# A change to a kernel

A Trainium2 kernel in Tile for eight cores. Each change is traced through the code before it is run; then its result is given, and at the end why.

## The inputs

From the reference program:

~~~python
D_MODEL = 1024
BATCH = 1
SEQ = 1024
DEPTH = 2
HEAD_DIM = 64
N_A_LAYERS = DEPTH // 2
N_B_LAYERS = DEPTH - N_A_LAYERS
MEM_LEN = 256
MEM_HEADS = 4
MEM_W = MEM_HEADS * HEAD_DIM
CONV_W = D_MODEL - MEM_W
CONV_K = 31
NSA_HEADS = (D_MODEL - MEM_W) // HEAD_DIM
NSA_W = NSA_HEADS * HEAD_DIM
NSA_KV_GROUPS = 2
HEADS_PER_GROUP = NSA_HEADS // NSA_KV_GROUPS
CMP_L = 32
CMP_STRIDE = 16
CMP_HID = 256
SEL_L = 64
N_SEL = 16
WIN = 512
Q_BLOCK = 128
D_FF = 4 * D_MODEL
KV_W = 6 * NSA_KV_GROUPS * HEAD_DIM
A_IN_W = 2 * CONV_W + MEM_W
B_IN_W = NSA_W + MEM_W + 3 * NSA_HEADS
kernel_name = 'yoco_conformer_nsa_hybrid'
~~~

The reference program's inputs, by name, type and shape, before any split over the cores:

~~~text
x: bfloat16 [1, 1024, 1024]
mem: bfloat16 [1, 256, 1024]
norm_mix_g: bfloat16 [2, 1024]
norm_mlp_g: bfloat16 [2, 1024]
mem_norm_g: bfloat16 [1024]
w_mem_kv: bfloat16 [2, 1024, 512]
mem_q_norm_g: bfloat16 [2, 64]
mem_k_norm_g: bfloat16 [2, 64]
w_out: bfloat16 [2, 1024, 1024]
w_mlp_in: bfloat16 [2, 1024, 4096]
w_mlp_out: bfloat16 [2, 4096, 1024]
a_w_in: bfloat16 [1, 1024, 1792]
a_b_glu: bfloat16 [1, 1536]
a_dw: bfloat16 [1, 31, 768]
a_dw_b: bfloat16 [1, 768]
a_ln_g: bfloat16 [1, 768]
a_ln_b: bfloat16 [1, 768]
b_w_in: bfloat16 [1, 1024, 1060]
b_gate_b: bfloat16 [1, 36]
b_q_norm_g: bfloat16 [1, 64]
kv_norm_g: bfloat16 [1024]
w_kv: bfloat16 [1024, 768]
k_norm_g: bfloat16 [3, 64]
cmp_pe_k: bfloat16 [32, 64]
cmp_pe_v: bfloat16 [32, 64]
cmp_w1_k: bfloat16 [2048, 256]
cmp_w2_k: bfloat16 [256, 64]
cmp_w1_v: bfloat16 [2048, 256]
cmp_w2_v: bfloat16 [256, 64]
~~~

## The kernel

This version passes the check below. Parts that the changes do not touch are left out, as marked.

~~~python
import numpy as np
import ml_dtypes
from concourse import mybir
import concourse.bass as bass
F32 = mybir.dt.float32
BF = mybir.dt.bfloat16
F16 = mybir.dt.float16
I32 = mybir.dt.int32
AF = mybir.ActivationFunctionType
ALU = mybir.AluOpType
AX = mybir.AxisListType
ALL = [list(range(8))]
NEG = -1.0e30
# ... lines 14 to 16 left out
def _tables():
# ... lines 18 to 23 left out
    cm = np.where((n[None, :] * 16 + 31 <= t[:, None]) & (n[None, :] < 63), 0.0, NEG)
    cm = cm.reshape(8, 128, 64)
    cmt = np.zeros((8, 128, 128))
    cmt[:, :64, :] = cm.transpose(0, 2, 1)
    percore = np.concatenate([cm, cmt], axis=2)
# ... lines 29 to 42 left out
def kernel(tc, ins, outs):
    nc = tc.nc
    V, S, G, T = nc.vector, nc.scalar, nc.gpsimd, nc.tensor
# ... lines 46 to 53 left out
    with es:
        cp = es.enter_context(tc.sbuf_pool(name="cp", bufs=1))
        wk = es.enter_context(tc.sbuf_pool(name="wk", bufs=1))
        pp = es.enter_context(tc.psum_pool(name="pp", bufs=1))
        def big(shape=(128, 2, 512), dt=F32, name="pbig"):
            return pp.tile(list(shape), dt, tag="big", bufs=2, name=name)
        def small(shape=(128, 512), dt=F32, name="psm"):
            return pp.tile(list(shape), dt, tag="sm", bufs=3, name=name)
        def outp(shape=(128, 6, 65), dt=F32, name="po"):
            return pp.tile(list(shape), dt, tag="po", bufs=1, name=name)
# ... lines 64 to 67 left out
        pid = nc.sync.partition_id()
        E = mybir.EngineType
        es.enter_context(tc.manual_schedule(engines={E.PE, E.Activation, E.DVE, E.Pool, E.SP}))
        def drain(*gens):
            for g in gens:
                for _ in g:
                    pass
# ... lines 75 to 83 left out
        dw_rows = wk.tile([31, 768], BF, tag="q16", name="dw_rows")
# ... lines 85 to 95 left out
        dma(out=xm[:], in_=x[0, bass.ds(pid * 128, 128), :])
        xh = cp.tile([32, 1024], BF, tag="mixT", name="xh")
        dma(out=xh[:], in_=x[0, bass.ds((pid * 128 + 992) % 1024, 32), :])
# ... lines 99 to 113 left out
        dma(out=fl[:], in_=d_fl[bass.ds(pid, 1), :, :].rearrange("o p f -> (o p) f"))
# ... lines 115 to 120 left out
        dma(out=g_rows[32:33, :], in_=ins["k_norm_g"][1:3, :].rearrange("a d -> (a d)").unsqueeze(0))
# ... lines 122 to 128 left out
        awq = cp.tile([128, 8, 256], BF, tag="r4", bufs=3, name="awq")
        dma(out=awq[:], in_=a_w[:, :, 1536:1792])
        memx = cp.tile([128, 2, 1024], BF, tag="r4", bufs=3, name="memx")
# ... lines 132 to 137 left out
        def load_wmk(l):
            w = slot([128, 8, 512], BF, f"wmk{l}")
            dma(out=w[:], in_=ins["w_mem_kv"][l, :, :].rearrange("(k p) n -> p k n", p=128))
            wmk.append(w)
        load_wmk(0)
        aw = []
        for i in range(3):
# ... lines 145 to 147 left out
            aw.append(w)
        gate = [None]
        def touch(w):
            if gate[0] is not None:
                G.tensor_copy(w[0:1, 0, 0:1], gate[0])
        def load_wout(l):
            v = ins["w_out"][l, :, :].rearrange("(k p) n -> p k n", p=128)
            us = []
            for i in range(2):
                w = ring([128, 4, 1024], f"wo{l}_{i}")
                if i == 0:
                    touch(w)
                dma(out=w[:], in_=v[:, 4 * i : 4 * i + 4, :])
                us.append(w)
            return us
        def load_mlp(l):
            vi = ins["w_mlp_in"][l, :, :].rearrange("(k p) n -> p k n", p=128)
            vo = ins["w_mlp_out"][l, :, :].rearrange("(f p) n -> p f n", p=128)
            wi, wo = [], []
            for i in range(8):
                w = ring([128, 8, 512], f"wi{l}_{i}")
                dma(out=w[:], in_=vi[:, :, i * 512 : (i + 1) * 512])
                wi.append(w)
            for i in range(8):
                w = ring([128, 16, 256], f"wp{l}_{i}")
                dma(out=w[:], in_=vo[:, (i % 2) * 16 : (i % 2 + 1) * 16, (i // 2) * 256 : (i // 2 + 1) * 256])
                wo.append(w)
            return wi, wo
        wo0 = load_wout(0)
# ... lines 177 to 182 stand in the diff
            V.tensor_scalar(out=ve[0:p, 0:n], in0=src, scalar1=eps, scalar2=None, op0=ALU.add)
            G.tensor_tensor(out=dst, in0=ve[0:p, 0:n], in1=mhalf[0:p, :].to_broadcast([p, n]), op=ALU.pow)
        def sumsq(src, dst):
            p, n = src.shape
            jk = wk.tile([128, 1024], BF, tag="junk", bufs=2, name="jk")
            S.activation(jk[0:p, 0:n], src, AF.Square, scale=0.03125, accum_out=dst)
        def rms_of(ss):
            rs = wk.tile([128, 1], F32, tag="rs", bufs=4, name="rs")
            rsqrt(rs[0 : ss.shape[0], :], ss, 1e-6)
            return rs
        def sum_tile(n=1):
            return wk.tile([128, 4], F32, tag="ss", bufs=4, name="ss")
        def norm_split(src, rs, g, low, between=None):
            h32 = cp.tile([128, 1024], F32, tag="xres", bufs=2, name="h32")
            V.scalar_tensor_tensor(out=h32[:], in0=src, scalar=rs[:, :], in1=g[:, :], op0=ALU.mult, op1=ALU.mult)
            hi = wk.tile([128, 1024], F16, tag="h16", bufs=2, name="hi")
            S.copy(hi[:], h32[:])
            if between is not None:
                next(between)
# ... lines 202 to 208 stand in the diff
                sq = wk.tile([128, 4, 64], F32, tag="hsq", bufs=2, name="hsq")
            S.activation(view(sq[:, 0:nh, :]), src3, AF.Square, scale=0.125)
# ... lines 211 to 216 stand in the diff
            if gap is None and out_lo is None:
                V.tensor_tensor(out=(out3 if len(out3.shape) == len(src3.shape) else view(out3)), in0=src3, in1=view(rb), op=ALU.mult)
                yield
                return
            tmp = wk.tile([128, 4, 64], F32, tag="htmp", bufs=2, name="htmp")
            V.tensor_tensor(out=tmp[:, 0:nh, :], in0=src3, in1=rb, op=ALU.mult)
            if gap is not None:
                gbc = gap.unsqueeze(1).to_broadcast([128, nh, 64])
                dst = out3 if out_lo is None else tmp[:, 0:nh, :]
                V.tensor_tensor(out=dst, in0=tmp[:, 0:nh, :], in1=gbc, op=ALU.mult)
            if out_lo is not None:
                V.tensor_copy(out3, tmp[:, 0:nh, :])
                V.tensor_tensor(out=out_lo, in0=tmp[:, 0:nh, :], in1=out3, op=ALU.subtract)
            yield
        def normed(xin, rs):
            xn = wk.tile([128, 1024], F16, tag="h16", bufs=2, name="xn")
            V.tensor_scalar(out=xn[:, 0:512], in0=xin[:, 0:512], scalar1=rs[:], scalar2=None, op0=ALU.mult)
            S.activation(xn[:, 512:1024], xin[:, 512:1024], AF.Copy, scale=rs[:])
            pts = []
            for b in range(2):
                pt = small([128, 4, 128], F16, "ptn")
                for k in range(4):
                    T.transpose(pt[:, k, :], xn[:, (4 * b + k) * 128 : (4 * b + k + 1) * 128], id16)
                pts.append(pt)
            return pts
        def with_gain(pts, dst, gc):
            V.tensor_tensor(out=dst[:, 0:4, :], in0=pts[0][:], in1=gc[:, 0:4].unsqueeze(2).to_broadcast([128, 4, 128]), op=ALU.mult)
            for k in range(4):
                S.activation(dst[:, 4 + k, :], pts[1][:, k, :], AF.Copy, scale=gc[:, 4 + k : 5 + k])
        def transpose8(h, p):
            pt = small([128, 8, 128], F16, "ptr")
# ... lines 248 to 250 left out
        def warm(n):
            pw = big((128, 2, 512), F32, "pw")
            for _ in range(n):
                T.matmul(pw[:, 0, :], idb, cb[:, 0:512], start=True, stop=True, skip_group_check=True)
        km0 = cp.tile([128, 4, 256], F16, tag="km", name="km0")
        vm0 = cp.tile([128, 2, 4, 65], F16, tag="vm", name="vm0")
        kd0 = cp.tile([128, 4, 256], F16, tag="km0", name="kd0")
        qth = cp.tile([128, 4, 128], F16, tag="qtm", name="qth")
        G.memset(qth[64:128, :, :], 0.0)
        G.memset(km0[64:128, :, :], 0.0)
        G.memset(km0[64:65, :, :], 1.0)
        G.memset(vm0[:, :, :, 64:65], 1.0)
        dwt = small([128, 6, 32], BF, "dwt")
# ... lines 264 to 266 left out
        V.tensor_scalar(out=dwT[:], in0=dwt[:, :, 0:31], scalar1=0.5, scalar2=None, op0=ALU.mult)
        def build(j, eng, n):
            dg = dgs[j]
            for k0 in range(0, 31, n):
                m = min(n, 31 - k0)
                if eng is S:
                    for k in range(k0, k0 + m):
                        S.activation(dg[:, k, :], idb, AF.Copy, scale=dwT[:, j, k : k + 1])
                else:
                    eng.tensor_tensor(
                        out=dg[:, k0 : k0 + m, :],
                        in0=idb.unsqueeze(1).to_broadcast([128, m, 128]),
                        in1=dwT[:, j, k0 : k0 + m].unsqueeze(2).to_broadcast([128, m, 128]),
                        op=ALU.mult,
                    )
                yield
        bd = [build(0, V, 8), build(1, V, 8), build(2, S, 4), build(3, G, 8), build(4, G, 8), build(5, V, 8)]
# ... lines 284 to 292 left out
        h_m, h_ml = norm_split(xm[:], rs_m, gb["mix0"], G)
        h_h = wk.tile([128, 1024], F16, tag="h16", bufs=2, name="h_h")
        V.scalar_tensor_tensor(out=h_h[0:32, :], in0=xh[:], scalar=rs_h[0:32, :], in1=gb["mix0"][0:32, :], op0=ALU.mult, op1=ALU.mult)
# ... lines 296 to 299 left out
        S.copy(hT[:, 4:8, 32:160], pt[:, 4:8, :])
# ... lines 301 to 304 left out
        drain(bd[0])
        next(bd[3])
        next(bd[3])
        pvt = small([128, 256], BF, "pvt")
# ... lines 309 to 318 left out
        V.tensor_scalar(out=gk[:, 0:1], in0=gk[:, 0:1], scalar1=gk[:, 1:2], scalar2=0.125, op0=ALU.mult, op1=ALU.mult)
        for i in (2, 4):
            V.tensor_scalar(out=gk[0:64, i : i + 1], in0=gk[0:64, i : i + 1], scalar1=gk[0:64, i + 1 : i + 2], scalar2=0.125, op0=ALU.mult, op1=ALU.mult)
        bgh = cp.tile([128, 6], F32, name="bgh")
        V.tensor_scalar(out=bgh[:], in0=pv[:, 6:12], scalar1=0.5, scalar2=None, op0=ALU.mult)
        lnp = cp.tile([128, 12], F32, name="lnp")
        V.tensor_scalar(out=lnp[:], in0=pv[:, 18:30], scalar1=0.5, scalar2=None, op0=ALU.mult)
        mixT = cp.tile([128, 8, 128], F16, tag="mixT", name="mixT0")
        gm = cp.tile([128, 1, 64], F32, name="gm")
        V.tensor_tensor(out=gm[:], in0=gh[:, 0:1, :], in1=gh[:, 1:2, :], op=ALU.mult)
        V.tensor_scalar(out=gm[:], in0=gm[:], scalar1=0.125, scalar2=None, op0=ALU.mult)
        vT = cp.tile([128, 6, 160], F16, tag="v2", name="vT")
        pcv = big((128, 2, 512), F32, "pcv")
        pcf = pcv[:].rearrange("p a b -> p (a b)")
        bst = wk.tile([128, 3, 6], F32, tag="bst", name="bst")
        def proj(j):
            ub = small([128, 2, 160], F32, "ub")
# ... lines 336 to 339 left out
            S.activation(ua[:], ub[:, 0, :], AF.Identity, bias=pv[:, j : j + 1])
            th = wk.tile([128, 160], F32, tag="th", bufs=2, name="th")
            S.activation(th[:], ub[:, 1, :], AF.Tanh, bias=bgh[:, j : j + 1], scale=0.5)
            V.scalar_tensor_tensor(out=vT[:, j, :], in0=th[:], scalar=1.0, in1=ua[:], op0=ALU.add, op1=ALU.mult)
            V.tensor_scalar(out=vT[:, j, 0:32], in0=vT[:, j, 0:32], scalar1=fl[:, 0:1], scalar2=None, op0=ALU.mult)
        def conv(j):
            for k in range(31):
                T.matmul(pcf[:, j * 128 : (j + 1) * 128], vT[:, j, 2 + k : 130 + k], dgs[j][:, k, :], start=False, stop=(k == 30 and j in (3, 5)), skip_group_check=True)
            if j % 2 == 1:
                V.bn_stats(out=bst[:, j // 2, :], in_=pcf[:, (j - 1) * 128 : (j + 1) * 128])
        qts = [None, None]
        def mem_query():
            qm0 = wk.tile([128, 4, 2, 64], F16, tag="qm0", name="qm0")
            hn = headnorm(pq[:].rearrange("p (h d) -> p h d", h=4), 4, None, qm0[:, :, 0, :], qm0[:, :, 1, :])
            next(hn)
            yield
            drain(hn)
            yield
            pqt = small([128, 4, 128], F16, "pqt0")
            for h in range(4):
                T.transpose(pqt[:, h, :], qm0[:, h, :, :].rearrange("p a d -> p (a d)"), id16)
            qts[0] = qt0 = cp.tile([128, 4, 128], F16, name="qt0")
            V.tensor_copy(qt0[:], pqt[:])
            qts[1] = qth
            S.copy(qth[0:64, :, :], pqt[0:64, :, :])
            yield
        memT = cp.tile([128, 8, 256], F16, tag="r4", bufs=3, name="memT")
        memTl = cp.tile([128, 8, 256], F16, tag="r4", bufs=3, name="memTl")
        sa_ = sum_tile()
        rs_a = []
        for a in range(2):
            sumsq(memx[:, a, :], sa_[:, a : a + 1])
            rs_a.append(rms_of(sa_[:, a : a + 1]))
        next(bd[1])
        warm(4)
        pt = transpose8(h_ml, 128)
# ... lines 376 to 382 stand in the diff
        mq = mem_query()
        next(mq)
        for i, dst in enumerate((memT, memTl)):
            for a in range(2):
                pt = transpose8(pair[a][i], 128)
                V.tensor_copy(dst[:, 0:4, a * 128 : (a + 1) * 128], pt[:, 0:4, :])
                S.copy(dst[:, 4:8, a * 128 : (a + 1) * 128], pt[:, 4:8, :])
        next(mq)
        next(bd[3])
        next(bd[4])
        kvv = ins["w_kv"][:, :].rearrange("(k p) n -> p k n", p=128)
        bwv = ins["b_w_in"][0, :, :].rearrange("(k p) n -> p k n", p=128)
        wkvA = slot([128, 8, 512], BF, "wkvA")
        wkvB = cp.tile([128, 8, 256], BF, tag="r4", bufs=3, name="wkvB")
        wbs = [slot([128, 8, 512], BF, f"wb{i}") for i in range(2)]
        wbg = cp.tile([128, 8, 36], BF, name="wbg")
        dma(out=wkvA[:], in_=kvv[:, :, 256:768])
        dma(out=wkvB[:], in_=kvv[:, :, 0:256])
        for i in range(2):
# ... lines 402 to 406 left out
        dma(out=pc_t[:], in_=d_pc[bass.ds(pid, 1), :, :].rearrange("o p f -> (o p) f"))
        load_wmk(1)
        w1, w2 = [], []
        for nm_ in ("k", "v"):
            w = slot([128, 16, 256], BF, "w1" + nm_)
            dma(out=w[:], in_=ins["cmp_w1_" + nm_][:, :].rearrange("(k p) n -> p k n", p=128))
            w1.append(w)
            w = cp.tile([128, 2, 64], BF, name="w2" + nm_)
            dma(out=w[:], in_=ins["cmp_w2_" + nm_][:, :].rearrange("(k p) n -> p k n", p=128))
            w2.append(w)
# ... lines 417 to 420 left out
        def mem_kv0():
            knd = {}
            def first(a):
                pm = small([128, 512], F32, "pm")
                asl = slice(a * 128, (a + 1) * 128)
                for k in range(8):
                    T.matmul(pm[:], memT[:, k, asl], wmk[0][:, k, :], start=(k == 0), stop=False, skip_group_check=True)
                for k in range(8):
                    T.matmul(pm[:, 0:256], memTl[:, k, asl], wmk[0][:, k, 0:256], start=False, stop=(k == 7), skip_group_check=True)
                kn = wk.tile([128, 4, 3, 64], F16, tag="kn0", bufs=1, name="kn0")
                hn = headnorm(pm[:, 0:256].rearrange("p (h d) -> p h d", h=4), 4, gm[:, 0, :], kn[:, :, 0, :], kn[:, :, 2, :])
                next(hn)
                S.copy(vm0[:, a, :, 0:64], pm[:, 256:512].rearrange("p (h d) -> p h d", h=4))
                knd[a] = (kn, hn)
            def second(a):
                kn, hn = knd[a]
                drain(hn)
                V.tensor_copy(kn[:, :, 1, :], kn[:, :, 0, :])
            def third(a):
                kn = knd[a][0]
                asl = slice(a * 128, (a + 1) * 128)
                pk = small([128, 2, 4, 128], F16, "pk")
                for h in range(4):
                    T.transpose(pk[:, 0, h, :], kn[:, h, 0:2, :].rearrange("p a d -> p (a d)"), id16)
                    T.transpose(pk[0:64, 1, h, :], kn[:, h, 2, :], id16)
                V.tensor_copy(kd0[:, :, asl], pk[:, 0, :, :])
                S.copy(km0[0:64, :, asl], pk[0:64, 1, :, :])
            for f, a in ((first, 0), (second, 0), (first, 1), (third, 0), (second, 1), (third, 1)):
                f(a)
                yield
            Kmem.append((kd0, km0))
            Vmem.append(vm0)
        def mem_kv1(km, vm):
            kn = wk.tile([128, 8, 64], F16, tag="kn", bufs=1, name="kn")
            pm = big((128, 2, 512), F32, "pm1")
            for a, k0, k1 in ((0, 0, 8), (1, 0, 2), (1, 2, 8)):
                for k in range(k0, k1):
                    T.matmul(pm[:, a, :], memT[:, k, a * 128 : (a + 1) * 128], wmk[1][:, k, :], start=(k == 0), stop=(k == 7))
                if k1 < 8:
                    yield
            yield
            sq = cp.tile([128, 8, 64], F32, tag="r4", bufs=3, name="hsqm")
# ... lines 463 to 471 stand in the diff
                    T.transpose(pk[0:64, h, :], kn[:, 4 * a + h, :], id16)
                S.activation(km[0:64, :, a * 128 : (a + 1) * 128], pk[0:64, :, :], AF.Copy, scale=gk[0:64, 4:5])
                yield
        def query_copy(qt, h0, nh):
            qa = wk.tile([128, 6, 128], F16, tag="qa", bufs=2, name="qa")
            G.tensor_copy(qa[:, 0:nh, :], qt[:, h0 : h0 + nh, :])
            return qa
        def with_max(qa, nh, m):
            nm = wk.tile([128, 6], F16, tag="nm", bufs=3, name="nm")
            V.tensor_scalar(out=nm[:, 0:nh], in0=m[:, 0:nh], scalar1=PAD, scalar2=-1.0, op0=ALU.max, op1=ALU.mult)
            per = (nh + 1) // 2
            for b in range(2):
                pr = small([128, 512], F32, "pr")
                for i in range(per):
                    T.matmul(pr[64:65, i * 128 : (i + 1) * 128], nm[:, b * per + i : b * per + i + 1], id16, start=True, stop=True)
                S.copy(qa[64:65, b * per : (b + 1) * per, :].rearrange("p h q -> p (h q)"), pr[64:65, 0 : per * 128])
            return per
        def weighted(nh, qa, per, tiles, k_of, v_of, mask_of, np_, done, out=outp):
            po = out()
            pts = []
            def scores(kt):
                st = big((128, 2, 512), F32, "st")
                mk = mask_of(kt)
                for b in range(2):
                    o = st[0:np_, b, 0 : per * 128]
                    k_of(kt, b, o, qa, mk is None)
                    if mk is not None:
                        T.matmul(o, idb[0:np_, 0:np_], mk.unsqueeze(1).to_broadcast([np_, per, 128]), start=False, stop=True)
                pt = wk.tile([128, 2, 384], F16, tag="pt", bufs=3, name="pt")
                S.activation(pt[0:np_, :, 0 : per * 128], st[0:np_, :, 0 : per * 128], AF.Exp)
                pts.append(pt)
            def values(kt):
                for h in range(nh):
# ... lines 505 to 522 left out
        def recip_sum(po, nh):
            rc = wk.tile([128, 6], F32, tag="rc", bufs=3, name="rc")
            V.tensor_scalar(out=rc[:, 0:nh], in0=po[:, 0:nh, 64], scalar1=1e-30, scalar2=None, op0=ALU.max)
            V.reciprocal(out=rc[:, 0:nh], in_=rc[:, 0:nh])
            return rc
        def mem_attention(l, qts, out3):
# ... lines 529 to 531 left out
            for b in range(2):
                pm = small([128, 2, 256], F32, "pms")
                for h in range(2):
                    for i, (kt_, q) in enumerate(pairs):
                        T.matmul(pm[:, h, :], q[:, 2 * b + h, :], kt_[:, 2 * b + h, :], start=(i == 0), stop=(i == last))
                V.tensor_reduce(out=m[:, 2 * b : 2 * b + 2], in_=pm[:], axis=AX.X, op=ALU.max)
# ... lines 538 to 546 left out
            def done(po):
                rc = recip_sum(po, 4)
                V.tensor_tensor(out=out3, in0=po[:, 0:4, 0:64], in1=rc[:, 0:4].unsqueeze(2).to_broadcast([128, 4, 64]), op=ALU.mult)
            yield from weighted(4, qa, per, 2, k_of, lambda kt, h: Vmem[l][:, kt, h, :], lambda kt: None, 128, done)
        def mem_branch0():
# ... lines 552 to 554 left out
            ptm = small([128, 2, 128], F16, "ptm")
# ... lines 556 to 559 left out
        mb = mem_branch0()
# ... lines 561 to 567 left out
        next(mb)
# ... lines 569 to 571 left out
        next(mb)
        next(bd[4])
        next(mb)
# ... lines 575 to 577 left out
        next(mb)
        next(bd[4])
        proj(5)
        next(bd[2])
        next(mb)
        for b, (c0, c1) in enumerate(((0, 512), (512, 768))):
            T.matmul(pcf[:, c0:c1], onesb[0:1, :], dwb[:, c0:c1], start=True, stop=False, skip_group_check=True)
        next(bd[5])
        conv(0)
        drain(bd[2])
        next(mb)
        conv(1)
        next(bd[5])
        next(mb)
        conv(2)
        next(bd[5])
        next(mb)
        conv(3)
        next(mb)
        conv(4)
# ... lines 598 to 614 stand in the diff
        for i in (0, 1):
            for j in range(3):
                c = 3 * i + j
                T.transpose(pyt[i][:, j, :], yn[:, c * 128 : (c + 1) * 128], id16)
        for j in range(3):
            V.tensor_scalar(out=yy[:, j, :], in0=pyt[0][:, j, :], scalar1=lnp[:, j : j + 1], scalar2=lnp[:, 6 + j : 7 + j], op0=ALU.mult, op1=ALU.add)
        for j in range(3, 6):
            S.activation(yy[:, j, :], pyt[1][:, j - 3, :], AF.Identity, bias=lnp[:, 6 + j : 7 + j], scale=lnp[:, j : j + 1])
        for i in range(2):
            sl = slice(3 * i, 3 * i + 3)
            S.activation(ty[:, sl, :], yy[:, sl, :], AF.Tanh)
            V.scalar_tensor_tensor(out=mixT[:, sl, :], in0=ty[:, sl, :], scalar=1.0, in1=yy[:, sl, :], op0=ALU.add, op1=ALU.mult)
        def out_proj(wo, xin, xo, early, late):
            ss = sum_tile()
            px = big((128, 2, 512), F32, "px")
            def mm(b, k, first, last):
                mT, kk_ = k
                T.matmul(px[:, b, :], mT, wo[kk_ // 4][:, kk_ % 4, b * 512 : (b + 1) * 512], start=first, stop=last)
            for n, k in enumerate(early):
                for b in range(2):
# ... lines 635 to 645 left out
        warm(4)
# ... lines 647 to 649 left out
        def mlp(l, xin, rs, g, wi, wo, finish, between, chunks):
            hm = cp.tile([128, 8, 128], F16, tag="hTt", bufs=2, name="hm")
            warm(8)
            with_gain(normed(xin, rs), hm, g)
            hid = cp.tile([128, 32, 128], F16, tag="hk", name=f"hid{l}")
            for u in range(8):
                ph = small([128, 4, 128], F32, "ph")
# ... lines 657 to 661 left out
                V.tensor_tensor(out=hid[:, 4 * u : 4 * u + 4, :], in0=r_[:], in1=r_[:], op=ALU.mult)
            between()
            for c, (c0, c1) in enumerate(chunks):
                px = small([128, 256], F32, "pmo")
                q = c0 // 256
                for f in range(32):
                    T.matmul(px[:, 0 : c1 - c0], hid[:, f, :], wo[2 * q + f // 16][:, f % 16, c0 - q * 256 : c1 - q * 256], start=(f == 0), stop=(f == 31))
                finish(c, slice(c0, c1), px[:, 0 : c1 - c0])
# ... lines 670 to 676 left out
        Kg = slot([128, 15, 256], F16, "Kg")
        Vg = slot([128, 15, 256], F16, "Vg")
        Vs = cp.tile([128, 8, 2, 65], F16, tag="v2", name="Vs")
        Vw = cp.tile([128, 5, 2, 65], F16, name="Vw")
# ... lines 681 to 683 left out
        vm1 = cp.tile([128, 2, 4, 65], F16, tag="vm", name="vm1")
        def fills():
            G.memset(km1[64:128, :, :], 0.0)
            G.memset(km1[64:65, :, :], 1.0)
            G.memset(vm1[:, :, :, 64:65], 1.0)
            for t in (qtm1, qt1):
                G.memset(t[64:128, :, :], 0.0)
                G.memset(t[64:66, :, :], 1.0)
                G.memset(t[64:65, :, :], 0.0)
            G.memset(Vs[:, :, :, 64:65], 1.0)
            G.memset(Vw[:, :, :, 64:65], 1.0)
            G.memset(Vc[:, :, 64:65], 1.0)
            G.memset(Kc[64:128, :, :], 0.0)
            G.memset(Kc[64:65, :, :], 1.0)
        def between0():
            fills()
            for t in (Kg, Vg):
                G.memset(t[:, 0:7, :], 0.0)
        mlp(0, x1[:], rs_1, gT[:, 0, :], mlp0[0], mlp0[1], fin0, between0, [(256 * c, 256 * c + 256) for c in range(4)])
        mk1 = mem_kv1(km1, vm1)
        next(mk1)
        Ka = cp.tile([128, 4, 1024], F16, tag="hk", name="Ka")
        for i in range(4):
            dma(out=Ka[64:128, i, :], in_=d_kr[bass.ds(pid, 1), :, :].rearrange("o p f -> (o p) f"))
        s2s = sum_tile()
        V.tensor_reduce(out=s2s[:, 0:1], in_=s2_[:], axis=AX.X, op=ALU.add)
        rs_x = rms_of(s2s[:, 0:1])
        hkT = cp.tile([128, 8, 128], F16, tag="hTt", bufs=2, name="hkT")
        hqT = cp.tile([128, 8, 128], F16, tag="hTt", bufs=2, name="hqT")
        pts = normed(x2[:], rs_x)
        next(mk1)
        with_gain(pts, hkT, gT[:, 2, :])
        with_gain(pts, hqT, gT[:, 3, :])
        next(mk1)
        Cg = cp.tile([128, 8, 256], F16, tag="r4", bufs=3, name="Cg")
        with tc.collective(replica_groups=ALL, shared_outs=[Kg[:, 7:15, :], Cg[:], Vg[:, 7:15, :]], sems=3) as cc:
            pkv = small([128, 512], F32, "pkv")
            for k in range(8):
                T.matmul(pkv[:], hkT[:, k, :], wkvA[:, k, :], start=(k == 0), stop=(k == 7))
            kk = wk.tile([128, 2, 2, 64], F16, tag="kk", name="kk")
            hn = headnorm(pkv[:].rearrange("p (a b d) -> p a b d", a=2, d=64)[:, :, 0:2, :], 4, None, kk[:].rearrange("p g a d -> p a g d"))
            next(hn)
            vsend = wk.tile([128, 256], F16, tag="vsend", bufs=3, name="vsend")
            S.copy(vsend[:].rearrange("p (a d) -> p a d", a=2), pkv[:].rearrange("p (a b d) -> p a b d", a=2, b=2)[:, :, 1, :])
            pu = [outp([128, 512], F32, "pu0")]
            for k in range(8):
                T.matmul(pu[0][:], hqT[:, k, :], wbs[0][:, k, :], start=(k == 0), stop=(k == 7))
            pkc_ = small([128, 256], F32, "pkc_")
# ... lines 732 to 741 stand in the diff
            ksend = wk.tile([128, 2, 128], F16, tag="ksend", name="ksend")
            V.tensor_scalar(out=ksend[:], in0=pk[:], scalar1=gk[:, 0:1], scalar2=None, op0=ALU.mult)
            pcs = small([128, 4, 64], F32, "pcs")
            for i in range(4):
                for p in range(2):
                    T.matmul(pcs[64 * p : 64 * p + 64, i, :], csend0[:, i * 64 : (i + 1) * 64], par16[:, p * 64 : (p + 1) * 64], start=True, stop=True)
            csend = wk.tile([128, 4, 64], F16, tag="vsend", bufs=3, name="csend")
            V.tensor_copy(csend[:], pcs[:])
            for (dst, src), r in zip(
                ((Kg[:, 7:15, :], ksend[:].rearrange("p i t -> p (i t)")), (Cg[:], csend[:].rearrange("p i t -> p (i t)")), (Vg[:, 7:15, :], vsend[:])),
                cc.sems,
            ):
# ... lines 754 to 772 stand in the diff
            for h in range(n):
                T.transpose(pt[0:64, h, :], q16[:, c0 + h, :], id16)
            if c0 == 12:
                S.copy(qtm1[0:64, :, :], pt[0:64, 0:4, :])
            elif c0 == 0:
                V.tensor_copy(qt1[0:64, 0:6, :], pt[0:64, 0:6, :])
            else:
# ... lines 780 to 785 stand in the diff
        peT = cp.tile([128, 2, 16], BF, name="peT")
        S.copy(peT[:], ppe[:])
        hb_c = cp.tile([128, 4], F32, name="hb_c")
        phb = small([128, 4], F32, "phb")
        for it in range(4):
# ... lines 791 to 797 stand in the diff
            for k in range(8):
                T.matmul(pg[:], hqT[:, k, :], wbg[:, k, :], start=(k == 0), stop=(k == 7))
            gf = gates[:].rearrange("p h b -> p (h b)")
            V.tensor_tensor(out=gf, in0=pg[:], in1=gateb[:], op=ALU.add)
            yield
            q_t(6)
            yield
            q_t(12)
            S.activation(gf, gf, AF.Tanh, scale=0.5)
# ... lines 807 to 819 stand in the diff
            if br is not None:
                V.tensor_tensor(out=rc[:, 0:n], in0=rc[:, 0:n], in1=gates[:, g * 6 : g * 6 + 6, br], op=ALU.mult)
            return rc[:, 0:n].unsqueeze(2).to_broadcast([128, n, 64])
# ... lines 823 to 829 stand in the diff
            else:
                tmp = wk.tile([128, 6, 64], F32, tag="ctmp", bufs=1, name="ctmp")
                G.tensor_tensor(out=tmp[:], in0=ps[:, 0:n, 0:64], in1=bc, op=ALU.mult)
                G.tensor_tensor(out=dst, in0=dst, in1=tmp[:], op=ALU.add)
        def combine_last(po, g, br):
            bc = gated_sums(po, 6, g, br)
            tmp = wk.tile([128, 6, 64], F32, tag="ctmp", bufs=1, name="ctmp")
            V.tensor_tensor(out=tmp[:], in0=po[:, :, 0:64], in1=bc, op=ALU.mult)
            V.tensor_tensor(out=mix1[:, g * 384 : g * 384 + 384].rearrange("p (h d) -> p h d", d=64), in0=acc[:, g * 6 : g * 6 + 6, :], in1=tmp[:], op=ALU.add)
        class Stage:
            ready = False
            def prepare(self):
                if self.qa_tag == "qa":
                    self.qa = wk.tile([128, 6, 128], F16, tag="qa", bufs=2, name="qa")
                else:
                    self.qa = cp.tile([128, 6, 128], F16, tag=self.qa_tag, bufs=2, name="qa")
                G.tensor_copy(self.qa[:, 0 : self.nh, :], self.qt[:, self.h0 : self.h0 + self.nh, :])
            def shift(self):
                nh, per = self.nh, self.nh // 2
                if self.m2 is not None:
# ... lines 850 to 852 left out
                V.tensor_scalar(out=nm[:, 0:nh], in0=self.m[:, 0:nh], scalar1=PAD, scalar2=-1.0, op0=ALU.max, op1=ALU.mult)
                yield
                for b in range(2):
                    pr = small([128, 512], F32, "pr")
                    for i in range(per):
                        T.matmul(pr[64:65, i * 128 : (i + 1) * 128], nm[:, b * per + i : b * per + i + 1], id16, start=True, stop=True)
                    (V.tensor_copy if b == 1 and self is slc0 else S.copy)(self.qa[64:65, b * per : (b + 1) * per, :].rearrange("p h q -> p (h q)"), pr[64:65, 0 : per * 128])
                self.ready = True
                yield
            def scores(self, kt):
                per, np_ = self.nh // 2, self.np_
                st = big((128, 2, 512), F32, "st")
                mk = self.mask_of(kt)
                for b in range(2):
                    o = st[0:np_, b, 0 : per * 128]
                    self.keys(kt, b, o, mk is None)
                    if mk is not None:
                        T.matmul(o, idb[0:np_, 0:np_], mk.unsqueeze(1).to_broadcast([np_, per, 128]), start=False, stop=True)
# ... lines 871 to 873 left out
            def values(self, kt, pt):
                per = self.nh // 2
                if kt == 0:
                    self.po = outp()
                for h in range(self.nh):
# ... lines 879 to 888 left out
        class Branch(Stage):
            nh, np_, qt = 6, 128, qt1
# ... lines 891 to 894 left out
            def maxima(self):
                half = self.nk // 2
                for h in range(6):
                    for i in range(2):
                        o = i * half
                        pf = small([128, 512], F32, "ps1")
                        ms_ = [(c - o, mk) for c, mk in self.mask if o <= c < o + half]
                        T.matmul(pf[:, 0:half], qt1[:, self.h0 + h, :], Ka[:, self.kidx, self.koff + o : self.koff + o + half], start=True, stop=not ms_, skip_group_check=True)
# ... lines 903 to 906 left out
            def keys(self, kt, b, o, stop):
                T.matmul(o, Ka[:, self.kidx, self.koff + kt * 128 : self.koff + (kt + 1) * 128], self.qa[:, b * 3 : b * 3 + 3, :], start=True, stop=stop)
        class Compressed(Stage):
            nh, np_, tiles, qt, m2 = 6, 64, 1, qt1, None
# ... lines 911 to 913 left out
            def maxima(self):
                self.m = wk.tile([128, 6], F32, tag="m6", bufs=3, name="m6")
                ps = small([128, 6, 64], F32, "psc")
                T.matmul(ps[:], idb, pc_t[:, 0:64].unsqueeze(1).to_broadcast([128, 6, 64]), start=True, stop=False, skip_group_check=True)
                for h in range(6):
                    T.matmul(ps[:, h, :], qt1[:, self.h0 + h, :], Kc[:, self.g, :], start=False, stop=(h == 5), skip_group_check=True)
                V.tensor_reduce(out=self.m[:], in_=ps[:], axis=AX.X, op=ALU.max)
# ... lines 921 to 927 left out
        class Memory(Stage):
            nh, np_, tiles, qt, h0, m2 = 4, 128, 2, qtm1, 0, None
            def __init__(self, finish, qa_tag):
                self.__dict__.update(locals())
            def maxima(self):
                self.m = wk.tile([128, 6], F32, tag="m6", bufs=3, name="m6")
                for b in range(2):
                    pm = small([128, 2, 256], F32, "pms")
                    for h in range(2):
                        T.matmul(pm[:, h, :], qtm1[:, 2 * b + h, :], km1[:, 2 * b + h, :], start=True, stop=True)
                    V.tensor_reduce(out=self.m[:, 2 * b : 2 * b + 2], in_=pm[:], axis=AX.X, op=ALU.max)
# ... lines 939 to 946 left out
        def branch_end(n, g, br, first, out=None):
            return lambda po: combine(po, n, g, br, first, out)
        def slc_stage(g, tag):
            return Branch(g, 1024, 0, g, ((896, caus),), lambda kt, h: Vs[:, kt, g, :], lambda kt: causT if kt == 7 else None, branch_end(6, g, 1, g == 0), tag)
        def win_stage(g, finish, tag):
            return Branch(g, 640, 384, 2 + g, ((0, far), (512, caus)), lambda kt, h: Vw[:, kt, g, :], lambda kt: {0: farT, 4: causT}.get(kt), finish, tag)
# ... lines 953 to 956 left out
        def compress():
            C2 = cp.tile([128, 4, 520], F16, tag="r4", bufs=3, name="C2")
            G.memset(C2[:, :, 512:520], 0.0)
            yield
            for i in range(4):
                (V.tensor_copy if i < 2 else S.copy)(C2[:, i, 0:512].rearrange("p (r t) -> p r t", t=64), Cg[:, :, i * 64 : (i + 1) * 64])
            uu2 = cp.tile([128, 2, 4, 128], F32, tag="r4", bufs=3, name="uu2")
# ... lines 964 to 966 left out
            def hidden(i):
                for t in range(2):
                    it = i * 2 + t
                    ph = small([128, 128], F32, "phid")
# ... lines 971 to 975 left out
                    S.activation(uu[:, it, :], ph[:, 0:128], AF.Identity, bias=hb_c[:, it : it + 1])
                    S.activation(u2[:, it, :], uu[:, it, :], AF.Square)
            def gelu(i):
                sl = slice(2 * i, 2 * i + 2)
                V.scalar_tensor_tensor(out=u2[:, sl, :], in0=u2[:, sl, :], scalar=1.0 / 0.044715, in1=uu[:, sl, :], op0=ALU.add, op1=ALU.mult)
                yield
                S.activation(u2[:, sl, :], u2[:, sl, :], AF.Tanh, scale=0.7978845608028654 * 0.044715)
                yield
                V.scalar_tensor_tensor(out=ge[:, sl, :], in0=u2[:, sl, :], scalar=1.0, in1=uu[:, sl, :], op0=ALU.add, op1=ALU.mult)
                yield
            def keys_end():
                yield from gelu(0)
                pkc = small([128, 64], F32, "pkc")
# ... lines 989 to 991 left out
                V.tensor_scalar(out=kc_raw[:, 0, :], in0=pkc[:], scalar1=0.5, scalar2=None, op0=ALU.mult)
                kc16 = wk.tile([128, 1, 64], F16, tag="kc16", name="kc16")
                hn = headnorm(kc_raw[:], 1, None, kc16[:])
                next(hn)
                yield
                drain(hn)
                yield
                pkt = small([128, 128], F16, "pkt")
                T.transpose(pkt[0:64, :], kc16[:, 0, :], id16)
                V.tensor_scalar(out=Kc[0:64, :, :], in0=pkt[0:64, :].rearrange("p (g n) -> p g n", g=2), scalar1=gk[0:64, 2:3], scalar2=None, op0=ALU.mult)
                yield
            def values_end():
                yield from gelu(1)
                pvc = small([64, 2, 64], F32, "pvc")
# ... lines 1006 to 1008 left out
                S.activation(Vc[:, :, 0:64], pvc[:], AF.Copy, scale=0.5)
                yield
            yield from hidden(0)
            ke = keys_end()
            for _ in hidden(1):
                next(ke, None)
                yield
            ve_ = values_end()
            for _ in ke:
                next(ve_, None)
                yield
            yield from ve_
        def mixed(a, b, n=1):
            for _ in a:
                for _ in range(n):
                    next(b, None)
                yield
        def chain(*gens):
            for g in gens:
                yield from g
# ... lines 1029 to 1036 stand in the diff
            for _ in range(n):
                next(g, None)
                yield
        def second():
            yield
# ... lines 1042 to 1068 stand in the diff
        )
        seq = [(st, kt) for st in (slc0, mem1, win0, cmp0, cmp1, slc1, win1) for kt in range(st.tiles)]
        rates = [2.4] * 25 + [0] * 5
        pts, owed = [], 0.0
        for n, (st, kt) in enumerate(seq):
            while not st.ready:
                next(side)
            pts.append(st.scores(kt))
            owed += rates[n]
            while owed >= 1.0:
                owed -= 1.0
                next(side, None)
            if n >= 2:
                seq[n - 2][0].values(seq[n - 2][1], pts[n - 2])
        drain(side)
        mixT1 = cp.tile([128, 8, 128], F16, tag="mixT", name="mixT1")
        x3 = cp.tile([128, 1024], F32, tag="xres", bufs=2, name="x3")
        def transposed(ks):
            pt = small([128, 8, 128], F16, "ptr")
            for i, k in enumerate(ks):
                T.transpose(pt[:, i, :], mix1[:, k * 128 : (k + 1) * 128], id16)
            return pt
        S.copy(mix1[:, 0:384], acc[:, 0:6, :].rearrange("p h d -> p (h d)"))
        pt = transposed((0, 1, 2, 6, 7))
        S.copy(mixT1[:, 0:3, :], pt[:, 0:3, :])
        S.copy(mixT1[:, 6:8, :], pt[:, 3:5, :])
# ... lines 1095 to 1104 left out
        def between1():
            for i in range(2):
                fins.append(slot([128, 2, 8, 256], BF, f"fin{i}"))
            views = []
            for c0, c1 in chunks:
                q = c0 // 256
                views.append(fins[q // 2][:, q % 2, :, c0 - q * 256 : c1 - q * 256])
            cc1.append(views)
            cc1.append(es.enter_context(tc.collective(replica_groups=ALL, shared_outs=[f[:] for f in fins], sems=len(chunks))))
# ... lines 1114 to 1122 left out
~~~

## The check

Each version is built for the chip and then run in the instruction-level simulator with its race detector on. The run must end, and the outputs must be finite and agree with the reference within bounds. A version can fail by a data race, a semaphore race, a deadlock, NaN or inf, wrong values, a read of memory that it has not written, or a refusal by the build. The simulator fills memory that was never written with NaN and refuses most reads of bytes that still belong to an earlier tile. Tile gives a tile its slot at its first write; tiles of one tag take their slots in the order in which the code first writes them, while other ready work may be reordered; a deadlock over slots is found when the kernel is built.

## Change 1, to the kernel above

~~~diff
--- before.py
+++ after.py
@@ -177,6 +177,8 @@
         mlp0 = load_mlp(0)
         mhalf = cp.tile([128, 1], F32, name="mhalf")
         V.memset(mhalf[:], -0.5)
+        ones_f = cp.tile([128, 1], F32, name="ones_f")
+        V.memset(ones_f[:], 1.0)
         def rsqrt(dst, src, eps):
             p, n = src.shape
             ve = wk.tile([128, 16], F32, tag="ve", bufs=2, name="ve")
@@ -202,7 +204,7 @@
             lo = wk.tile([128, 1024], F16, tag="junk", bufs=2, name="lo")
             low.tensor_tensor(out=lo[:], in0=h32[:], in1=hi[:], op=ALU.subtract)
             return hi, lo
-        def headnorm(src3, nh, gap, out3, out_lo=None, sq=None):
+        def headnorm(src3, nh, gap, out3, out_lo=None, sq=None, split=False):
             fold = len(src3.shape) == 4
             view = (lambda t: t.rearrange("p (a b) d -> p a b d", a=src3.shape[1])) if fold else (lambda t: t)
             if sq is None:
@@ -211,6 +213,8 @@
             ss = wk.tile([128, 16], F32, tag="hss", bufs=2, name="hss")
             V.tensor_reduce(out=ss[:, 0:nh], in_=sq[:, 0:nh, :], axis=AX.X, op=ALU.add)
             rs = wk.tile([128, 16], F32, tag="hrs", bufs=3, name="hrs")
+            if split:
+                yield
             rsqrt(rs[:, 0:nh], ss[:, 0:nh], 1e-6)
             yield
             rb = rs[:, 0:nh].unsqueeze(2).to_broadcast([128, nh, 64])
@@ -376,7 +380,7 @@
         S.copy(hTl[:], pt[:])
         pair = [norm_split(memx[:, a, :], rs_a[a], gb["mem"], V if a else G, bd[1] if a else None) for a in range(2)]
         warm(4)
-        pq = small([128, 256], F32, "pq")
+        pq = outp([128, 256], F32, "pq")
         for k in range(8):
             T.matmul(pq[:], hT[:, k, 32:160], awq[:, k, :], start=(k == 0), stop=False)
             T.matmul(pq[:], hTl[:, k, :], awq[:, k, :], start=False, stop=(k == 7))
@@ -463,9 +467,10 @@
             hn = headnorm(pm[:, :, 0:256].rearrange("p a (h d) -> p a h d", h=4), 8, None, kn[:], None, sq[:])
             next(hn)
             yield
+            S.copy(vm[:, :, :, 0:64], pm[:, :, 256:512].rearrange("p a (h d) -> p a h d", h=4))
+            yield
             drain(hn)
             yield
-            S.copy(vm[:, :, :, 0:64], pm[:, :, 256:512].rearrange("p a (h d) -> p a h d", h=4))
             for a in range(2):
                 pk = small([128, 4, 128], F16, "pk")
                 for h in range(4):
@@ -598,17 +603,14 @@
         next(mb)
         next(mb)
         conv(5)
-        drain(mb)
         mv_ = wk.tile([128, 2], F32, tag="mv", name="mv_")
         warm(9)
         V.bn_aggr(out=mv_[:], in_=bst[:].rearrange("p a b -> p (a b)"))
         rl = wk.tile([128, 1], F32, tag="rl", name="rl")
         rsqrt(rl[:], mv_[:, 1:2], 1e-5)
-        nb = wk.tile([128, 1], F32, tag="nb", name="nb")
-        V.scalar_tensor_tensor(out=nb[:], in0=mv_[:, 0:1], scalar=-1.0, in1=rl[:], op0=ALU.mult, op1=ALU.mult)
+        drain(mb)
         yn = wk.tile([128, 768], F16, tag="h16", bufs=2, name="yn")
-        V.tensor_scalar(out=yn[:, 0:512], in0=pcf[:, 0:512], scalar1=mv_[:, 0:1], scalar2=rl[:], op0=ALU.subtract, op1=ALU.mult)
-        S.activation(yn[:, 512:768], pcf[:, 512:768], AF.Identity, bias=nb[:], scale=rl[:])
+        V.tensor_scalar(out=yn[:], in0=pcf[:, 0:768], scalar1=mv_[:, 0:1], scalar2=rl[:], op0=ALU.subtract, op1=ALU.mult)
         yy = wk.tile([128, 6, 128], F16, tag="yy", bufs=1, name="yy")
         ty = wk.tile([128, 6, 128], F16, tag="ty", bufs=1, name="ty")
         pyt = [small([128, 3, 128], F16, f"pyt{i}") for i in range(2)]
@@ -732,10 +734,15 @@
             for k in range(8):
                 T.matmul(pkc_[:], hkT[:, k, :], wkvB[:, k, :], start=(k == 0), stop=(k == 7))
             drain(hn)
+            def q_norm(b, c0, n):
+                return headnorm(pu[b][:, c0 : c0 + n * 64].rearrange("p (h d) -> p h d", d=64), n, None, q16[:, 8 * b + c0 // 64 : 8 * b + c0 // 64 + n, :], None, hsq[:, b, :, :], split=True)
+            q16 = wk.tile([128, 16, 64], F16, tag="q16", name="q16")
+            hsq = cp.tile([128, 2, 8, 64], F32, tag="r4", bufs=3, name="hsq8")
+            q0 = q_norm(0, 0, 6)
+            next(q0)
+            next(mk1)
             csend0 = wk.tile([128, 256], F16, tag="vsend", bufs=3, name="csend0")
             S.copy(csend0[:], pkc_[:])
-            q16 = wk.tile([128, 16, 64], F16, tag="q16", name="q16")
-            hsq = cp.tile([128, 2, 8, 64], F32, tag="r4", bufs=3, name="hsq8")
             pk = small([128, 2, 128], F16, "pk1")
             for g in range(2):
                 T.transpose(pk[:, g, :], kk[:, g, :, :].rearrange("p a d -> p (a d)"), id16)
@@ -754,19 +761,13 @@
                 inc = cc.remote_dma_broadcast_einops(dst, src, remote_sem=r, repeat="R p f -> S p R f")
                 cc.wait_inc(r, inc, acquire=[dst])
         gate[0] = Vg[0:1, 7, 0:1]
-        def q_norm(b, c0, n):
-            return headnorm(pu[b][:, c0 : c0 + n * 64].rearrange("p (h d) -> p h d", d=64), n, None, q16[:, 8 * b + c0 // 64 : 8 * b + c0 // 64 + n, :], None, hsq[:, b, :, :])
-        q0 = q_norm(0, 0, 6)
         next(q0)
         next(mk1)
-        pu.append(small([128, 512], F32, "pu1"))
+        pu.append(big((128, 2, 512), F32, "pu1")[:, 0, :])
         for k in range(8):
             T.matmul(pu[1][:], hqT[:, k, :], wbs[1][:, k, :], start=(k == 0), stop=(k == 7))
         gate[0] = Cg[0:1, 0, 0:1]
         drain(q0)
-        q1 = [q_norm(0, 384, 2), q_norm(1, 0, 8)]
-        for g in q1:
-            next(g)
         def q_t(c0):
             n = 4 if c0 == 12 else 6
             pt = small([128, 8, 128], F16, "pqt")
@@ -780,6 +781,7 @@
                 S.copy(qt1[0:64, 6:12, :], pt[0:64, 0:6, :])
         warm(3)
         q_t(0)
+        q1 = [q_norm(0, 384, 2), q_norm(1, 0, 8)]
         ppe = small([128, 2, 16], BF, "ppe")
         for i in range(2):
             T.transpose(ppe[:, i, :], pe_rows[:, i, :], idb[0:16, 0:16])
@@ -791,7 +793,6 @@
             for lp in range(16):
                 T.matmul(phb[:, it : it + 1], w1[it // 2][:, lp, (it % 2) * 128 : (it % 2 + 1) * 128], peT[:, it // 2, lp : lp + 1], start=(lp == 0), stop=(lp == 15), skip_group_check=True)
         S.copy(hb_c[:], phb[:])
-        warm(2)
         gates = cp.tile([128, 12, 3], F32, name="gates")
         def other_queries():
             pg = small([128, 36], F32, "pg")
@@ -807,13 +808,13 @@
             V.tensor_scalar(out=gf, in0=gf, scalar1=1.0, scalar2=0.5, op0=ALU.add, op1=ALU.mult)
             yield
         mix1 = cp.tile([128, 1024], F16, tag="xm", name="mix1")
-        dv = V.partition_id()
-        def key_window(i):
+        dv, dg_ = V.partition_id(), G.partition_id()
+        def key_window(i, eng=G, d=dg_):
             a, g = divmod(i, 2)
-            V.tensor_copy(Ka[0:64, i, :].rearrange("p (r t) -> p r t", t=128), Kg[64 * a : 64 * a + 64, bass.ds(dv, 8), g * 128 : (g + 1) * 128])
+            eng.tensor_copy(Ka[0:64, i, :].rearrange("p (r t) -> p r t", t=128), Kg[64 * a : 64 * a + 64, bass.ds(d, 8), g * 128 : (g + 1) * 128])
         def value_window(dst, c0, off, n):
             for g in range(2):
-                V.tensor_copy(dst[:, :, g, 0:64], Vg[:, bass.ds(dv + off, n), c0 + g * 64 : c0 + (g + 1) * 64])
+                G.tensor_copy(dst[:, :, g, 0:64], Vg[:, bass.ds(dg_ + off, n), c0 + g * 64 : c0 + (g + 1) * 64])
         acc = cp.tile([128, 12, 64], F32, tag="c3", name="acc")
         def gated_sums(src, n, g, br):
             rc = recip_sum(src, n)
@@ -823,7 +824,11 @@
         def combine(po, n, g, br, first, out=None):
             ps = cp.tile([128, 6, 65], F32, tag="r4", bufs=3, name="posb")
             S.copy(ps[:, 0:n, :], po[:, 0:n, :])
-            bc = gated_sums(ps, n, g, br)
+            rc = wk.tile([128, 6], F32, tag="rcp", bufs=2, name="rcp")
+            G.tensor_scalar(out=rc[:, 0:n], in0=ps[:, 0:n, 64], scalar1=1e-30, scalar2=None, op0=ALU.max)
+            one = ones_f[:, 0:1].to_broadcast([128, n]) if br is None else gates[:, g * 6 : g * 6 + 6, br]
+            G.tensor_tensor(out=rc[:, 0:n], in0=one, in1=rc[:, 0:n], op=ALU.divide)
+            bc = rc[:, 0:n].unsqueeze(2).to_broadcast([128, n, 64])
             dst = acc[:, g * 6 : g * 6 + 6, :] if out is None else out
             if first or out is not None:
                 G.tensor_tensor(out=dst, in0=ps[:, 0:n, 0:64], in1=bc, op=ALU.mult)
@@ -1029,8 +1034,13 @@
         cm = compress()
         oq = other_queries()
         next(cm)
-        key_window(0)
+        key_window(0, V, dv)
+        for g in q1:
+            next(g)
+        for g in q1:
+            next(g)
         slc0.prepare()
+        next(cm)
         wo1 = load_wout(1)
         mlp1 = load_mlp(1)
         def take(g, n):
@@ -1042,27 +1052,27 @@
             drain(*q1)
             yield
         pre = chain(second(), cm, oq, mk1)
+        key_window(2)
+        value_window(Vs, 0, 0, 8)
         drain(mixed(slc0.maxima(), pre, 2))
         drain(slc0.shift())
         def call(f, *a):
             f(*a)
             yield
-        key_window(2)
-        value_window(Vs, 0, 0, 8)
         win0.prepare()
+        key_window(1)
+        value_window(Vw, 128, 3, 5)
         early = chain(pre, call(mem1.prepare), mem1.maxima(), mem1.shift())
         small_ones = chain(call(cmp0.prepare), call(cmp1.prepare), cmp0.maxima(), cmp1.maxima(), cmp0.shift(), cmp1.shift())
         side = chain(
             mixed(win0.maxima(), early),
             early,
-            call(value_window, Vw, 128, 3, 5),
             win0.shift(),
-            call(key_window, 1),
             mixed(slc1.maxima(), small_ones),
             small_ones,
             call(slc1.prepare),
+            call(key_window, 3),
             slc1.shift(),
-            call(key_window, 3),
             call(win1.prepare),
             win1.maxima(),
             win1.shift(),
~~~

### Trace

1. The hunks, in order.
   - `ones_f`: a [128,1] F32 tile, memset on V.
   - `headnorm`: optional `yield` between the reduce and `rsqrt`.
   - `pq`: moves from tag "sm" to tag "po".
   - `mem_kv1`: the `vm` copy from `pm` moves before `drain(hn)`, with its own `yield`.
   - Layer-norm tail: `drain(mb)` moves after `rsqrt`; `nb` and the S half go, and V writes all 768 columns of `yn`.
   - Collective block: `q_norm`, `q16`, `hsq`, `q0`, one `next(q0)` and an extra `next(mk1)` move in.
   - `pu1`: moves from "sm" to "big"; the starts of `q1` move later; `warm(2)` goes.
   - Window copies: mostly on G, with G's partition id.
   - `combine`: reciprocal and gate move to G, with new tag "rcp".
   - Main sequence: window copies, the two `q1` rounds and one `next(cm)` are repositioned.

2. `ones_f`: `V.memset(ones_f[:], 1.0)` fills all 128 partitions in setup, and its reader is G in `combine`. The bytes exist under that name before the first read.

3. `pq` in tag "po", one slot. Its readers are the Square and the multiply of `mem_query`'s headnorm, both issued by the first two `next(mq)`. The next "po" tile is the `po = out()` of `weighted` in the mem branch, whose scores need `qts`, made after those reads. `pu0` comes later still. The single slot passes along in code order, so this closes.

4. Layer-norm tail. Can V read `pcf[:, 0:768]` in one instruction? `pcf` spans two 2 KiB banks; the Trainium skill's PSUM page limits one matmul's output to one bank and states no such limit for a VectorE read. There is one PSUM input, with two [128,1] scalars. `mv_` and `rl` are written before it, `yn` has 768 columns, and `nb` has no reader left. `drain(mb)` only finishes the memory branch before `yn`. Closed.

5. `split=True`: q0 has yields after the reduce, after `rsqrt`, and at the end. The calls are `next(q0)` in the collective (Square and reduce), `next(q0)` after it (`rsqrt`), then `drain(q0)` (multiply into `q16`). `q_t(0)` follows and reads heads 0 to 5, the six written. The two `q1` loops give one round each of Square/reduce and `rsqrt`; `second` ends with `drain(*q1)`.

6. Tag "r4", three slots. First writes now run Cg, hsq8, hsqm, C2, uu2. hsqm has its reduce in the same `mk1` step, so C2 can take its place; hsq8 is last read by the first `q1` round, ahead of the second `next(cm)`. memT and wkvB have had their last matmuls before hsq8 and hsqm. No holder has a later read that blocks a taker.

7. Tag "hrs", three slots: `mk1`'s rs, and later the two of `q1`, live together; q0's is finished before them. Three fit.

8. Tag "big", two slots of two banks. Which big tiles are live at `warm(3)`? Counting `mk1`: its loop yields after (0,0,8) and after (1,0,2); (1,2,8) does not yield, and the `yield` below it ends the third step. The three `next(mk1)` before `Cg` take these. The fourth, new inside the collective, does `next(hn)`: Square, reduce, `rsqrt`. The fifth, after the collective, does `S.copy(vm[...], pm[...])` and yields. The sixth would run `drain(hn)`, whose multiply `V.tensor_tensor(out=..., in0=src3, in1=view(rb))` reads `pm` again. No sixth step comes before `warm(3)`; the remainder of `mk1` stands last in `pre = chain(second(), cm, oq, mk1)`. So pm1 holds one big slot there.

9. The other slot: `pu.append(big((128, 2, 512), F32, "pu1")[:, 0, :])`, written by the eight matmuls right after the fifth `mk1` step. Slicing bank 0 does not shrink the tile. Its reader is `q_norm(1, 0, 8)`, now created after `q_t(0)` and first advanced after `key_window(0, V, dv)`; its last read is in `drain(*q1)`. So pu1 is live as well. In the old code pu1 sat in "sm", leaving a second big slot for `pw`.

10. Next in code stands `warm(3)`: `pw = big((128, 2, 512), F32, "pw")`, written by `T.matmul(pw[:, 0, :], ...)`. This is a third big tile with both slots held. Freeing pm1 needs V's multiply in `mk1`'s sixth step; freeing pu1 needs the S Square and V multiply of `q1`. Could either run while the PE waits? The kernel enters `tc.manual_schedule` naming PE, Activation, DVE, Pool and SP, which reads as keeping the written order per engine. On V, before either multiply, stands `V.tensor_copy(qt1[0:64, 0:6, :], pt[0:64, 0:6, :])` of `q_t(0)`, whose `pt` comes from `T.transpose` calls issued after `pw`'s matmul. On S, before the `q1` Square, stands `S.copy(peT[:], ppe[:])`, also fed by later PE transposes. So PE waits for V or S, and they wait for PE: a cycle over slots. If ready work on V could overtake, the pm1 multiply depends only on finished work and would break the cycle; the printed lines point to fixed order.

11. Remaining places. G window copies read SBUF `Kg`/`Vg` and write SBUF; none touches PSUM, which the Trainium skill's GPSIMD page forbids. `bass.ds(dg_, 8)` uses G's own id. With id at most 7, rows end at 15; `value_window(Vw, 128, 3, 5)` ends at 15 too. Readers: slc0 reads Ka index 0, win0 index 2, slc1 index 1, win1 index 3, each copied before its `maxima`.

12. `combine` on G: `ps` is copied to SBUF by S first, so the divide and max have SBUF operands. For `br` None the numerator broadcasts `ones_f` over n; otherwise it is the six gates of the group, with n = 6. The max with 1e-30 keeps the divisor nonzero.

13. Weighing: the dtype, range and space-of-memory checks hold. The slot shortage at `pw` is met while building, before any run, and follows from pm1 and pu1 both having reads that stand after `warm(3)`. The remaining doubt is whether V's later multiply may be placed ahead. The forecast is a deadlock over the two "big" slots, found by the build.

Verdict before the run: it deadlocks (chance of passing: 17 in 100).

### Result

The version was refused by the build.

~~~text
AssertionError: tensor_tensor on nc.gpsimd: divide with in0 dt.float32, in1 dt.float32 and out dt.float32 has no Pool-engine datapath: with a floating-point out the Pool engine runs only pow, or add, subtract and mult on floating-point inputs (neuron-cc: NCC_IBIR766 "the Pool engine only supports pow/add/subtract/mult for float TensorTensor", or NCC_IXCG966 / NCC_IXCG083 when in0 is a 32- or 64-bit integer); use nc.vector.tensor_tensor
~~~

## Trying a fix

The message refuses a Pool `tensor_tensor` with op divide, both inputs and the output float32; with a float output Pool runs only pow, or add, subtract and mult. The change brought it in with `combine`: `G.tensor_tensor(out=rc[:, 0:n], in0=one, in1=rc[:, 0:n], op=ALU.divide)`, where `rc`, `ones_f` and `gates` are all F32. Step 12 checked memory space and the divisor's range, not the operation. The repair must give gate / max(sum, 1e-30) on Pool from allowed operations: raise the clamped sum to -1, then multiply by the gate where `br` is not None. `rsqrt` already uses pow on G with a broadcast exponent. Moving the divide to V, as the message suggests, would undo the change's purpose. The other printed G `tensor_tensor` calls use pow, add, subtract or mult.

~~~diff
--- before.py
+++ after.py
@@ -178,6 +178,6 @@
         mhalf = cp.tile([128, 1], F32, name="mhalf")
         V.memset(mhalf[:], -0.5)
-        ones_f = cp.tile([128, 1], F32, name="ones_f")
-        V.memset(ones_f[:], 1.0)
+        mone = cp.tile([128, 1], F32, name="mone")
+        V.memset(mone[:], -1.0)
         def rsqrt(dst, src, eps):
             p, n = src.shape
@@ -827,6 +827,7 @@
             rc = wk.tile([128, 6], F32, tag="rcp", bufs=2, name="rcp")
             G.tensor_scalar(out=rc[:, 0:n], in0=ps[:, 0:n, 64], scalar1=1e-30, scalar2=None, op0=ALU.max)
-            one = ones_f[:, 0:1].to_broadcast([128, n]) if br is None else gates[:, g * 6 : g * 6 + 6, br]
-            G.tensor_tensor(out=rc[:, 0:n], in0=one, in1=rc[:, 0:n], op=ALU.divide)
+            G.tensor_tensor(out=rc[:, 0:n], in0=rc[:, 0:n], in1=mone[:, :].to_broadcast([128, n]), op=ALU.pow)
+            if br is not None:
+                G.tensor_tensor(out=rc[:, 0:n], in0=rc[:, 0:n], in1=gates[:, g * 6 : g * 6 + 6, br], op=ALU.mult)
             bc = rc[:, 0:n].unsqueeze(2).to_broadcast([128, n, 64])
             dst = acc[:, g * 6 : g * 6 + 6, :] if out is None else out
~~~

Pow and mult are allowed on Pool, and the base is at least 1e-30, so its inverse stays finite in float32. The exponent tile replaces `ones_f` at equal size. The feared "big" shortage should not follow: (0,0,8) does not yield, so the fifth `mk1` step drains its headnorm and frees pm1 before pu1 and `warm(3)`. The refusal came during tracing, so a slot deadlock or race behind left-out lines remains the main risk. Chance of passing: 80 in 100.

The patched version passed the check.

The pass confirms that the Pool divide was the fault and that no slot deadlock stood behind it. The patch cures it by forming the reciprocal with pow on G and, where `br` is not None, multiplying by the gate. It adds a Pool instruction for the gated branches and gives up no part of the change. No other printed place needs mending. The patched version was not run on a chip.

## Why change 1 failed

The deciding rule comes from the message: Pool has no float divide in `tensor_tensor`. The `tensor_scalar` with `ALU.max` just before it was accepted. Before the change, `combine` called `gated_sums`, whose `recip_sum` used `V.reciprocal` and whose gate multiply also ran on `V`, so no division reached Pool.

On a chip. The build refuses this version, so no program exists and nothing reaches a chip.

The trace in hindsight. Step 12 went wrong: that the engine has a float divide was assumed. The printed code gave a hint: `rsqrt` forms its root on `G` with `op=ALU.pow` and the column `mhalf`, and reciprocals go to `V.reciprocal`.

Steps 8 to 10 and 13 forecast a deadlock over the two "big" slots at `warm(3)`. The patched version leaves `pu1` in "big", `warm(3)` and the `mk1` calls alone and passes, so the cycle does not exist. Step 8 miscounted `mk1`: its loop yields only after (1, 0, 2). So the third `next(mk1)` does `next(hn)`, the fourth the copy into `vm`, and the fifth `drain(hn)`, whose multiply is the last read of `pm`. That multiply is issued before the matmuls of `pu1` and before `warm(3)`, so `pw` can take the slot of pm1 even with each engine kept in its written order.

Step 6 has the order of first writes wrong by the same miscount: hsqm is first written before Cg and hsq8. It is also first written before the matmuls that read `wkvB`, not after them as step 6 has it. Step 1 lets `q16` and `hsq` move into the collective block, but both already stood in it and only move up. By the true count, too, the `rs` of `mk1` that step 7 weighs is finished before `q1` starts. The conclusions of both steps that the slots suffice stand. Step 13's "the dtype, range and space-of-memory checks hold" did not cover what decided the case, since no step checked the operation against the engine.

To carry over. When a change moves arithmetic to the Pool engine, check each `tensor_tensor` operation with a float output against pow, add, subtract and mult, the last three on floating-point inputs, besides checking that its operands are in SBUF.
